# A change to a kernel

A Trainium2 kernel in Tile for eight cores. Each change is traced through the code before it is run; then its result is given, and at the end why.

## The inputs

From the reference program:

~~~python
D_MODEL = 1024
BATCH = 1
SEQ = 1024
DEPTH = 1
SB_HEADS = 8
SB_HEAD_DIM = D_MODEL // SB_HEADS
SB_WIDTH = SB_HEADS * SB_HEAD_DIM
SB_BLOCK = 128
HG_HEADS = 8
HG_KEY_DIM = 128
HG_VAL_DIM = D_MODEL // HG_HEADS
HG_KEY_WIDTH = HG_HEADS * HG_KEY_DIM
HG_VAL_WIDTH = HG_HEADS * HG_VAL_DIM
HG_CHUNK = 64
N_BRANCHES = 2
RMS_EPS = 1e-6
IN_WIDTHS = (SB_WIDTH, SB_WIDTH, SB_WIDTH, SB_WIDTH,
             HG_KEY_WIDTH, HG_KEY_WIDTH, HG_VAL_WIDTH, HG_VAL_WIDTH,
             N_BRANCHES * D_MODEL)
IN_WIDTH = sum(IN_WIDTHS)
kernel_name = "hybrid_stickbreak_hgrn2_gated"
_drawn_inputs = setup_float32
def setup_float32(seed: int = 0) -> dict:
    key = jax.random.key(0)
    ks = jax.random.split(key, 11)
    f32 = jnp.float32
    x = jax.random.normal(ks[0], (BATCH, SEQ, D_MODEL), f32)
    norm_g = 1.0 + 0.02 * jax.random.normal(ks[1], (DEPTH, D_MODEL), f32)
    w_in = jax.random.normal(ks[2], (DEPTH, D_MODEL, IN_WIDTH), f32) * D_MODEL ** -0.5
    b_gate = 0.1 * jax.random.normal(ks[3], (DEPTH, N_BRANCHES * D_MODEL), f32)
    lb_logits = 0.5 * jax.random.normal(ks[4], (DEPTH + 1, HG_HEADS, HG_KEY_DIM), f32)
    hg_norm_g = 1.0 + 0.02 * jax.random.normal(ks[5], (DEPTH, HG_HEADS, HG_VAL_DIM), f32)
    w_sb_proj = jax.random.normal(ks[6], (DEPTH, SB_WIDTH, D_MODEL), f32) * SB_WIDTH ** -0.5
    w_hg_proj = jax.random.normal(ks[7], (DEPTH, HG_VAL_WIDTH, D_MODEL), f32) * HG_VAL_WIDTH ** -0.5
    w_out = jax.random.normal(ks[8], (DEPTH, D_MODEL, D_MODEL), f32) * D_MODEL ** -0.5
    final_norm_g = 1.0 + 0.02 * jax.random.normal(ks[9], (D_MODEL,), f32)
    return {"x": x, "norm_g": norm_g, "w_in": w_in, "b_gate": b_gate, "lb_logits": lb_logits,
            "hg_norm_g": hg_norm_g, "w_sb_proj": w_sb_proj, "w_hg_proj": w_hg_proj,
            "w_out": w_out, "final_norm_g": final_norm_g}
def setup_float32(seed=0):
    import zlib
    import numpy as np
    out = dict(_drawn_inputs(seed))
    spreads = {}
    factors = {'norm_g': 4.786,
     'b_gate': 4.224,
     'lb_logits': 3.246,
     'hg_norm_g': 8.0,
     'final_norm_g': 2.849}
    for name, (base, spread) in spreads.items():
        noise = np.random.default_rng([zlib.crc32(name.encode()), seed]).standard_normal(out[name].shape)
        drawn = base * np.exp(spread * noise) if base else spread * noise
        out[name] = __import__('jax').numpy.asarray(drawn.astype(out[name].dtype))
    for name, factor in factors.items():
        out[name] = (out[name] * factor).astype(out[name].dtype)
    return out
def setup_inputs():
    return {k: jnp.asarray(v).astype(jnp.bfloat16) for k, v in setup_float32(0).items()}
~~~

## The kernel

This version passes the check below.

~~~python
import numpy as np
import ml_dtypes
from concourse import mybir, bass
from concourse.libnrt import get_dma_mask_from_physical, physical_to_logical_core_id
from concourse.kernels.custom_comms.operand import DstId, remote_transfer
F32 = mybir.dt.float32
BF = mybir.dt.bfloat16
U16 = mybir.dt.uint16
ALU = mybir.AluOpType
AF = mybir.ActivationFunctionType
PSUM = bass.MemoryType.PSUM
GROUP = [list(range(8))]
SCALE = 128.0 ** -0.5
EPS = 1e-6
NCH = 8
def input_shard_spec():
    return {}
def rank_dst(arm, r):
    lg = arm.logical - arm.logical % 8 + r
    for pnc in range(8):
        phys = (int(arm) // 8) * 8 + pnc
        if physical_to_logical_core_id(phys % 128, arm.node_id_4) == lg:
            return phys, DstId(rid=arm.pa.rid, pnc=pnc)
    raise AssertionError
def _consts():
    ident = np.eye(128, dtype=np.float32).astype(ml_dtypes.bfloat16)
    q = np.arange(128)
    neg = np.where(q[None, :] < q[:, None], 0.0, -1e30).astype(np.float32).astype(ml_dtypes.bfloat16)
    s = np.arange(128)[:, None]
    t = np.arange(128)[None, :]
    masks = [(s == t)]
    for h in (1, 2, 4, 8, 16, 32, 64):
        masks.append((s // (2 * h) == t // (2 * h)) & (s % (2 * h) < h) & (t % (2 * h) >= h))
    masks = np.stack(masks, axis=1).astype(np.uint16)
    return ident, neg, masks
def kernel(tc, ins, outs):
    nc = tc.nc
    V, S, T, P, SP = nc.vector, nc.scalar, nc.tensor, nc.gpsimd, nc.sync
    pid = SP.partition_id()
    x, w_in = ins["x"], ins["w_in"]
    ident_np, neg_np, masks_np = _consts()
    ident_d = nc.inline_tensor(ident_np, name="c_ident")
    neg_d = nc.inline_tensor(neg_np, name="c_neg")
    masks_d = nc.inline_tensor(masks_np, name="c_masks")
    with tc.sbuf_pool(name="sb", bufs=1) as sb, tc.sbuf_pool(name="wk", bufs=2) as wk, \
         tc.psum_pool(name="ps", bufs=2) as ps:
        ident = sb.tile([128, 128], BF, name="ident")
        xs = []
        for i in range(8):
            xi = sb.tile([128, 1024], BF, name=f"x{i}", tag=f"x{i}")
            xs.append(xi)
        small = sb.tile([16, 128], BF, name="small")
        wg = {}
        win = w_in[0].rearrange("(k p) c -> p k c", p=128)
        def load_group(g, name):
            t = sb.tile([128, 8, 128], BF, name=name)
            SP.dma_start(out=t[:], in_=win[:, :, bass.ds(pid * 128 + g * 1024, 128)])
            wg[name] = t
        def load_x(i):
            SP.dma_start(out=xs[i][:], in_=x[0, i * 128:(i + 1) * 128, :])
        load_x(0)
        S.dma_start(out=ident[:], in_=ident_d[:])
        S.dma_start(out=small[0:8, :], in_=ins["norm_g"][0].rearrange("(k p) -> k p", p=128))
        load_x(1)
        load_x(2)
        load_x(3)
        load_group(5, "wf")
        load_group(4, "whq")
        small2 = sb.tile([16, 128], BF, name="small2")
        SP.dma_start(out=small2[0:2, :], in_=ins["lb_logits"][:, bass.ds(pid, 1), :].rearrange("a b p -> (a b) p"))
        SP.dma_start(out=small2[2:4, :], in_=ins["b_gate"][0, bass.ds(pid * 256, 256)].rearrange("(k p) -> k p", p=128))
        SP.dma_start(out=small2[4:5, :], in_=ins["hg_norm_g"][0, bass.ds(pid, 1), :])
        load_x(4)
        load_group(0, "wq")
        load_x(5)
        load_group(1, "wk")
        load_x(6)
        load_x(7)
        masks = sb.tile([128, 8, 128], U16, name="masks")
        SP.dma_start(out=masks[:], in_=masks_d[:])
        neg = sb.tile([128, 128], BF, name="neg")
        SP.dma_start(out=neg[:], in_=neg_d[:])
        wvi = sb.tile([128, 8, 2, 128], BF, name="wvi", tag="w4a")
        SP.dma_start(out=wvi[:, :, 0, :], in_=win[:, :, bass.ds(pid * 128 + 2048, 128)])
        SP.dma_start(out=wvi[:, :, 1, :], in_=win[:, :, bass.ds(pid * 128 + 6144, 128)])
        load_group(7, "whz")
        load_group(3, "wz")
        wgate = sb.tile([128, 8, 256], BF, name="wgate", tag="w4b")
        SP.dma_start(out=wgate[:], in_=win[:, :, bass.ds(pid * 256 + 8192, 256)])
        xo = sb.tile([128, 1024], BF, name="xo", tag="x0")
        wproj = {}
        for nm in ("w_hg_proj", "w_sb_proj", "w_out"):
            t = sb.tile([128, 8, 1024], BF, name=nm)
            src = ins[nm][0].rearrange("(k p) c -> p k c", p=128)
            for hf in range(2):
                SP.dma_start(out=t[:, hf * 4:hf * 4 + 4], in_=src[:, hf * 4:hf * 4 + 4])
            wproj[nm] = t
        SP.dma_start(out=xo[:], in_=x[0, bass.ds(pid * 128, 128), :])
        gfin = sb.tile([128, 1024], BF, name="gfin", tag="x1")
        fg = ins["final_norm_g"]
        SP.dma_start(out=gfin[:], in_=fg[:].unsqueeze(0).broadcast_to([128, 1024]))
        warm = sb.tile([128, 512], BF, name="warm")
        V.memset(warm[:], 0.0)
        zero = sb.tile([128, 1], F32, name="zero")
        V.memset(zero[:], 0.0)
        wact = sb.tile([128, 1], F32, name="wact")
        S.activation(out=wact[:], in_=zero[:], func=AF.Sigmoid)
        nhalf = sb.tile([128, 8], F32, name="nhalf")
        P.memset(nhalf[:], -0.5)
        cols = sb.tile([128, 8], F32, name="cols")
        cols2 = sb.tile([128, 5], F32, name="cols2")
        lbt = sb.tile([128, 4], F32, name="lbt")
        def warm_up(n):
            wps = ps.tile([128, 512], F32, name="wps", tag="A")
            for i in range(n):
                T.matmul(wps[:], lhsT=warm[:, 0:128], rhs=warm[:], start=True, stop=True)
        def rsqrt_mean(out, sumsq, n, cnt):
            V.tensor_scalar(out=out, in0=sumsq, scalar1=1.0 / cnt, scalar2=EPS, op0=ALU.mult, op1=ALU.add)
            P.tensor_tensor(out=out, in0=out, in1=nhalf[:, 0:n], op=ALU.pow)
        hT = sb.tile([128, 8, 1024], BF, name="hT", tag="big")
        diags = []
        ss = sb.tile([128, 8, 4], F32, name="ss")
        def norm_tile(i):
            junk = wk.tile([128, 1024], BF, name="junk")
            S.activation(out=junk[:, 0:512], in_=xs[i][:, 0:512], func=AF.Square, accum_out=ss[:, i, 0:1])
            V.scalar_tensor_tensor(out=junk[:, 512:1024], in0=xs[i][:, 512:1024], scalar=1.0, in1=xs[i][:, 512:1024],
                                   op0=ALU.mult, op1=ALU.mult, accum_out=ss[:, i, 1:2])
            V.tensor_scalar(out=ss[:, i, 2:3], in0=ss[:, i, 0:1], scalar1=ss[:, i, 1:2], scalar2=1024.0 * EPS,
                            op0=ALU.add, op1=ALU.add)
            P.tensor_tensor(out=ss[:, i, 3:4], in0=ss[:, i, 2:3], in1=nhalf[:, 0:1], op=ALU.pow)
            dg = sb.tile([128, 128], BF, name=f"dg{i}")
            V.tensor_scalar(out=dg[:], in0=ident[:], scalar1=ss[:, i, 3:4], scalar2=32.0, op0=ALU.mult, op1=ALU.mult)
            diags.append(dg)
        def small_cols():
            cps = ps.tile([128, 512], F32, name="cps", tag="D")
            T.matmul(cps[:, 0:8], lhsT=small[0:8, :], rhs=ident[0:8, 0:8], start=True, stop=True)
            V.tensor_copy(out=cols[:, 0:8], in_=cps[:, 0:8])
        def small_cols2():
            cps = ps.tile([128, 512], F32, name="cps", tag="D")
            T.matmul(cps[:, 0:5], lhsT=small2[0:5, :], rhs=ident[0:5, 0:5], start=True, stop=True)
            V.tensor_copy(out=cols2[:], in_=cps[:, 0:5])
            V.tensor_tensor(out=lbt[:, 3:4], in0=cols2[:, 0:1], in1=cols2[:, 1:2], op=ALU.subtract)
            S.activation(out=lbt[:, 0:1], in_=lbt[:, 3:4], func=AF.Sigmoid)
            S.activation(out=lbt[:, 1:2], in_=lbt[:, 3:4], func=AF.Sigmoid, scale=-1.0)
            V.tensor_scalar(out=lbt[:, 2:3], in0=lbt[:, 1:2], scalar1=-1.0, scalar2=None, op0=ALU.mult)
        def transpose_half(hf):
            for k in range(8):
                tp = ps.tile([128, 512], F32, name="tp", tag="BCD"[k % 3])
                for i in range(4):
                    T.matmul(tp[:, i * 128:(i + 1) * 128], lhsT=xs[hf * 4 + i][:, k * 128:(k + 1) * 128],
                             rhs=diags[hf * 4 + i][:], start=True, stop=True)
                dst = hT[:, k, hf * 512:(hf + 1) * 512]
                if k % 2 == 0:
                    V.tensor_scalar(out=dst, in0=tp[:], scalar1=cols[:, k:k + 1], scalar2=None, op0=ALU.mult)
                else:
                    S.activation(out=dst, in_=tp[:], func=AF.Copy, scale=cols[:, k:k + 1])
        def proj(w, hf, c0=0):
            t = ps.tile([128, 512], F32, name="pj", tag="A")
            for k in range(8):
                T.matmul(t[:], lhsT=w[:, k, c0:c0 + 128], rhs=hT[:, k, hf * 512:(hf + 1) * 512],
                         start=(k == 0), stop=(k == 7))
            return t
        QK = [sb.tile([128, 2, 512], BF, name=f"QK{i}") for i in range(2)]
        Aa = [sb.tile([128, 512], F32, name=f"Aa{i}") for i in range(2)]
        Ab = [sb.tile([128, 256], F32, name=f"Ab{i}") for i in range(2)]
        def hg_fq(hf):
            t = proj(wg["wf"], hf)
            sig = wk.tile([128, 512], F32, name="sig")
            S.activation(out=sig[:], in_=t[:], func=AF.Sigmoid)
            P.tensor_scalar(out=Aa[hf][:], in0=sig[:], scalar1=lbt[:, 1:2], scalar2=lbt[:, 0:1], op0=ALU.mult, op1=ALU.add)
            V.tensor_scalar(out=QK[hf][:, 1], in0=sig[:], scalar1=lbt[:, 2:3], scalar2=lbt[:, 1:2], op0=ALU.mult, op1=ALU.add)
            t = proj(wg["whq"], hf)
            sg = wk.tile([128, 512], BF, name="sg")
            S.activation(out=sg[:], in_=t[:], func=AF.Sigmoid)
            V.tensor_tensor(out=QK[hf][:, 0], in0=t[:], in1=sg[:], op=ALU.mult)
        scf = [sb.tile([128, 4, 128], BF, name=f"scf{i}") for i in range(2)]
        for i in range(2):
            P.memset(scf[i][:], 0.0)
        def level_scores(hf, li):
            h = 0 if li == 0 else 2 ** (li - 1)
            t0 = 64 if h == 64 else 0
            t = ps.tile([128, 4, 128], F32, name="lv", tag="D")
            for c in range(4):
                o = c * 128
                T.matmul(t[:, c, t0:128], lhsT=QK[hf][:, 1, o:o + 128], rhs=QK[hf][:, 0, o + t0:o + 128], start=True, stop=True)
            if h < 32:
                V.copy_predicated(out=scf[hf][:], mask=masks[:, li, :].unsqueeze(1).broadcast_to([128, 4, 128]), data=t[:])
            else:
                for p0 in range(0, 128, 2 * h):
                    S.activation(out=scf[hf][p0:p0 + h, :, p0 + h:p0 + 2 * h], in_=t[p0:p0 + h, :, p0 + h:p0 + 2 * h], func=AF.Copy)
        cur, nxt = list(Aa), list(Ab)
        def level(hf, li):
            level_scores(hf, li)
            if li == 0:
                V.tensor_tensor(out=QK[hf][:, 0, :], in0=QK[hf][:, 0, :], in1=Aa[hf][:], op=ALU.mult)
                return
            h = 2 ** (li - 1)
            nb = 512 // (2 * h)
            a = cur[hf][:, 0:512 // h].rearrange("p (b two) -> p b two", two=2)
            q_r = QK[hf][:, 0, :].rearrange("p (b two h) -> p b two h", two=2, h=h)[:, :, 1, :]
            k_l = QK[hf][:, 1, :].rearrange("p (b two h) -> p b two h", two=2, h=h)[:, :, 0, :]
            V.tensor_tensor(out=q_r, in0=q_r, in1=a[:, :, 0:1].broadcast_to([128, nb, h]), op=ALU.mult)
            V.tensor_tensor(out=k_l, in0=k_l, in1=a[:, :, 1:2].broadcast_to([128, nb, h]), op=ALU.mult)
            V.tensor_tensor(out=nxt[hf][:, 0:nb], in0=a[:, :, 0], in1=a[:, :, 1], op=ALU.mult)
            cur[hf], nxt[hf] = nxt[hf], cur[hf]
        qT = sb.tile([128, 1024], BF, name="qT")
        kT = sb.tile([128, 1024], BF, name="kT")
        def sb_qk(hf):
            for nm, dst in (("wq", qT), ("wk", kT)):
                t = proj(wg[nm], hf)
                S.activation(out=dst[:, hf * 512:(hf + 1) * 512], in_=t[:], func=AF.Copy)
        warm_up(8)
        small_cols()
        warm_up(5)
        for i in range(4):
            norm_tile(i)
        transpose_half(0)
        small_cols2()
        hg_fq(0)
        for i in range(4, 8):
            norm_tile(i)
        sb_qk(0)
        transpose_half(1)
        hg_fq(1)
        for li in (0, 1):
            for hf in range(2):
                level(hf, li)
        sb_qk(1)
        vi = sb.tile([128, 8, 2, 128], BF, name="vi")
        for g in range(4):
            t = ps.tile([128, 2, 256], F32, name="pj", tag="A")
            for j in range(2):
                c = g * 2 + j
                for k in range(8):
                    T.matmul(t[:, j, :], lhsT=hT[:, k, c * 128:(c + 1) * 128], rhs=wvi[:, k].rearrange("p a b -> p (a b)"),
                             start=(k == 0), stop=(k == 7))
            S.activation(out=vi[:, g * 2:g * 2 + 2].rearrange("p a b c -> p a (b c)"), in_=t[:], func=AF.Copy)
        def a2a(dst, src, pat):
            with tc.collective(replica_groups=GROUP, shared_outs=[dst[:]], sems=1) as cc:
                (recv,) = cc.sems
                inc = cc.remote_dma_broadcast_einops(dst[:], src[:], remote_sem=recv, rearrange=pat)
                cc.wait_inc(recv, inc, acquire=[dst[:]])
        Sbf = sb.tile([128, 7, 128], BF, name="Sbf")
        S32 = sb.tile([128, 7, 128], F32, name="S32")
        KT = sb.tile([128, 8, 128], BF, name="KT")
        def hg_state():
            tp = ps.tile([128, 8, 128], BF, name="tpk", tag="C")
            for c in range(8):
                T.transpose(tp[:, c, :], QK[c // 4][:, 1, (c % 4) * 128:(c % 4 + 1) * 128], ident[:])
            S.activation(out=KT[:], in_=tp[:], func=AF.Copy)
            for g in range(2):
                t = ps.tile([128, 4, 128], F32, name="dS", tag="D")
                n = 4 if g == 0 else 3
                for j in range(n):
                    c = g * 4 + j
                    T.matmul(t[:, j, :], lhsT=KT[:, c, :], rhs=vi[:, c, 1, :], start=True, stop=True)
                for j in range(n):
                    c = g * 4 + j
                    if c == 0:
                        V.tensor_copy(out=S32[:, 0, :], in_=t[:, 0, :])
                    else:
                        V.scalar_tensor_tensor(out=S32[:, c, :], in0=S32[:, c - 1, :], scalar=cur[g][:, j:j + 1], in1=t[:, j, :],
                                               op0=ALU.mult, op1=ALU.add)
                    S.activation(out=Sbf[:, c, :], in_=S32[:, c, :], func=AF.Copy)
        oraw = sb.tile([128, 8, 128], BF, name="oraw", tag="x3")
        osb = sb.tile([128, 8, 128], BF, name="osb", tag="x7")
        def att_block(i):
            n = 128 * (i + 1)
            beta = wk.tile([128, 1024], BF, name="beta")
            om = wk.tile([128, 1024], F32, name="om")
            pb = wk.tile([128, 1026], BF, name="pb")
            ql = qT[:, i * 128:(i + 1) * 128]
            for c0 in range(0, n, 512):
                c1 = min(n, c0 + 512)
                z = ps.tile([128, 512], F32, name="z", tag="B")
                d0 = c1 if c1 < n else n - 128
                if d0 > c0:
                    T.matmul(z[:, 0:d0 - c0], lhsT=ql, rhs=kT[:, c0:d0], start=True, stop=True)
                if c1 == n:
                    T.matmul(z[:, d0 - c0:n - c0], lhsT=ql, rhs=kT[:, d0:n], start=True, stop=False)
                    T.matmul(z[:, d0 - c0:n - c0], lhsT=ident[:], rhs=neg[:], start=False, stop=True)
                S.activation(out=om[:, c0:c1], in_=z[:, 0:c1 - c0], func=AF.Sigmoid, scale=-SCALE)
                S.activation(out=beta[:, c0:c1], in_=z[:, 0:c1 - c0], func=AF.Sigmoid, scale=SCALE)
            V.memset(pb[:, n + 1:n + 2], 1.0)
            V.tensor_tensor_scan(out=pb[:, 1:n + 1][:, ::-1], data0=om[:, 0:n][:, ::-1],
                                 data1=zero[:, 0:1].broadcast_to([128, n]), initial=1.0, op0=ALU.mult, op1=ALU.add)
            V.tensor_tensor(out=beta[:, 0:n], in0=beta[:, 0:n], in1=pb[:, 2:n + 2], op=ALU.mult)
            tp = ps.tile([128, 8, 128], BF, name="tpw", tag="C")
            wT = wk.tile([128, 8, 128], BF, name="wT")
            for j in range(i + 1):
                T.transpose(tp[:, j, :], beta[:, j * 128:(j + 1) * 128], ident[:])
            S.activation(out=wT[:, 0:i + 1], in_=tp[:, 0:i + 1], func=AF.Copy)
            o = ps.tile([128, 128], F32, name="o", tag="D")
            for j in range(i + 1):
                T.matmul(o[:], lhsT=vi[:, j, 0, :], rhs=wT[:, j, :], start=(j == 0), stop=(j == i))
            S.activation(out=oraw[:, i, :], in_=o[:], func=AF.Copy)
        sz = sb.tile([128, 1024], BF, name="sz")
        shz = sb.tile([128, 1024], BF, name="shz")
        def silu_proj(w, dst, hf):
            t = proj(w, hf)
            sl = slice(hf * 512, hf * 512 + 512)
            sg = wk.tile([128, 512], BF, name="sg")
            S.activation(out=sg[:], in_=t[:], func=AF.Sigmoid)
            S.activation(out=dst[:, sl], in_=t[:], func=AF.Copy)
            V.tensor_tensor(out=dst[:, sl], in0=dst[:, sl], in1=sg[:], op=ALU.mult)
        for li, i in ((2, 7), (3, 6), (4, 5), (5, 4), (6, 3), (7, 2)):
            for hf in range(2):
                level(hf, li)
            att_block(i)
        hg_state()
        for i in (1, 0):
            att_block(i)
        gate = sb.tile([128, 8, 2, 128], BF, name="gate")
        gate_r = sb.tile([128, 8, 2, 128], BF, name="gate_r")
        for hv in range(2):
            for hf in range(2):
                t = proj(wgate, hf, hv * 128)
                S.activation(out=gate[:, hf * 4:hf * 4 + 4, hv, :], in_=t[:].rearrange("p (a b) -> p a b", b=128),
                             func=AF.Sigmoid, bias=cols2[:, 2 + hv:3 + hv])
        a2a(gate_r[:].rearrange("p r a b -> p r (a b)"), gate[:].rearrange("p r a b -> p r (a b)"), "R P S F -> S P R F")
        for hf in range(2):
            silu_proj(wg["whz"], shz, hf)
        hss = sb.tile([128, 8], F32, name="hss")
        hrs = sb.tile([128, 8], F32, name="hrs")
        on = sb.tile([128, 8, 128], BF, name="on")
        ohg = sb.tile([128, 8, 128], BF, name="ohg")
        for g in range(2):
            t = ps.tile([128, 4, 128], F32, name="ho", tag="D")
            for j in range(4):
                c = g * 4 + j
                T.matmul(t[:, j, :], lhsT=scf[g][:, j, :], rhs=vi[:, c, 1, :], start=True, stop=(c == 0))
                if c:
                    T.matmul(t[:, j, :], lhsT=QK[g][:, 0, j * 128:(j + 1) * 128], rhs=Sbf[:, c - 1, :], start=False, stop=True)
            for j in range(4):
                jk = wk.tile([128, 128], BF, name="jk")
                S.activation(out=jk[:], in_=t[:, j, :], func=AF.Square, accum_out=hss[:, g * 4 + j:g * 4 + j + 1])
            gs = slice(g * 4, g * 4 + 4)
            rsqrt_mean(hrs[:, gs], hss[:, gs], 4, 128.0)
            V.tensor_tensor(out=on[:, gs, :], in0=t[:], in1=hrs[:, gs].unsqueeze(2).broadcast_to([128, 4, 128]), op=ALU.mult)
            tp = ps.tile([128, 4, 128], BF, name="tpo", tag="C")
            for j in range(4):
                T.transpose(tp[:, j, :], on[:, g * 4 + j, :], ident[:])
            V.scalar_tensor_tensor(out=ohg[:, gs, :], in0=tp[:], scalar=cols2[:, 4:5],
                                   in1=shz[:].rearrange("p (c t) -> p c t", c=8)[:, gs, :], op0=ALU.mult, op1=ALU.mult)
        rhg = sb.tile([128, 8, 128], BF, name="rhg")
        a2a(rhg, ohg, "R P S F -> S P R F")
        for hf in (1, 0):
            silu_proj(wg["wz"], sz, hf)
        for hf in (1, 0):
            V.tensor_tensor(out=osb[:, hf * 4:hf * 4 + 4].rearrange("p a b -> p (a b)"),
                            in0=oraw[:, hf * 4:hf * 4 + 4].rearrange("p a b -> p (a b)"), in1=sz[:, hf * 512:hf * 512 + 512], op=ALU.mult)
        rsb = sb.tile([128, 8, 128], BF, name="rsb")
        a2a(rsb, osb, "R P S F -> S P R F")
        rsb = sb.tile([128, 8, 128], BF, name="rsb")
        a2a(rsb, osb, "R P S F -> S P R F")
        yT = sb.tile([128, 8, 128], BF, name="yT", tag="x4")
        y1 = sb.tile([128, 8, 128], BF, name="y1", tag="x5")
        y2 = sb.tile([128, 8, 128], BF, name="y2", tag="x6")
        for nm, r, y, g0 in (("w_hg_proj", rhg, y2, 4), ("w_sb_proj", rsb, y1, 0)):
            for g in range(2):
                t = ps.tile([128, 4, 128], F32, name="u", tag=(("C", "D"), ("A", "A"))[g0 == 0][g])
                for j in range(4):
                    c = g * 4 + j
                    for e in range(8):
                        T.matmul(t[:, j, :], lhsT=wproj[nm][:, e, c * 128:(c + 1) * 128], rhs=r[:, e, :],
                                 start=(e == 0), stop=(e == 7))
                gs = slice(g * 4, g * 4 + 4)
                gv = gate_r[:, g0 + g * 2:g0 + g * 2 + 2].rearrange("p a b c -> p (a b) c")
                V.tensor_tensor(out=y[:, gs, :], in0=t[:], in1=gv, op=ALU.mult)
        for g in range(2):
            gs = slice(g * 4, g * 4 + 4)
            V.tensor_tensor(out=yT[:, gs, :], in0=y1[:, gs, :], in1=y2[:, gs, :], op=ALU.add)
        res = sb.tile([128, 1024], F32, name="res", tag="w4a")
        rg = sb.tile([128, 1024], F32, name="rg", tag="w4b")
        fss = sb.tile([128, 6], F32, name="fss")
        pieces = [(0, 512), (512, 256), (768, 256)]
        for n, (c0, w) in enumerate(pieces):
            sl = slice(c0, c0 + w)
            t = ps.tile([128, 512], F32, name="pj", tag="B")
            for c in range(8):
                T.matmul(t[:, 0:w], lhsT=yT[:, c, :], rhs=wproj["w_out"][:, c, sl], start=(c == 0), stop=(c == 7))
            V.tensor_tensor(out=res[:, sl], in0=t[:, 0:w], in1=xo[:, sl], op=ALU.add)
            junk = wk.tile([128, 1024], BF, name="junk")
            S.activation(out=junk[:, 0:w], in_=res[:, sl], func=AF.Square, accum_out=fss[:, n:n + 1])
            V.tensor_tensor(out=rg[:, sl], in0=res[:, sl], in1=gfin[:, sl], op=ALU.mult)
            if n == 1:
                V.tensor_tensor(out=fss[:, 3:4], in0=fss[:, 0:1], in1=fss[:, 1:2], op=ALU.add)
        V.tensor_scalar(out=fss[:, 4:5], in0=fss[:, 3:4], scalar1=fss[:, 2:3], scalar2=1024.0 * EPS,
                        op0=ALU.add, op1=ALU.add)
        P.tensor_tensor(out=fss[:, 5:6], in0=fss[:, 4:5], in1=nhalf[:, 0:1], op=ALU.pow)
        fin = sb.tile([128, 1024], BF, name="fin", tag="x2")
        V.tensor_scalar(out=fin[:, 0:640], in0=rg[:, 0:640], scalar1=fss[:, 5:6], scalar2=32.0, op0=ALU.mult, op1=ALU.mult)
        V.tensor_scalar(out=fss[:, 4:5], in0=fss[:, 5:6], scalar1=32.0, scalar2=None, op0=ALU.mult)
        S.activation(out=fin[:, 640:1024], in_=rg[:, 640:1024], func=AF.Copy, scale=fss[:, 4:5])
        allo = sb.tile([128, 8, 1024], BF, name="allo", tag="big")
        P.memset(allo[:], 0.0)
        with tc.collective(replica_groups=GROUP, shared_outs=[allo[:]], sems=7) as cc:
            for arm in tc.SwitchCoreId([mybir.EngineType.Pool], n=128):
                me = arm.logical % 8
                phys, d = rank_dst(arm, 0)
                if me:
                    mask = get_dma_mask_from_physical(int(arm) % 128, phys % 128)
                    cc.remote_dma_fused([remote_transfer(dst_ids=[d], dma_engine_mask=mask, remote_sem=cc.sems[me - 1].sem,
                                                         src=fin[:], dst=allo[:, me])])
                else:
                    cc.wait_entry_barrier(synchronizes=[allo[:]])
                    for r in (1, 4, 2, 5, 3, 6, 7):
                        phys, d = rank_dst(arm, r)
                        mask = get_dma_mask_from_physical(phys % 128, int(arm) % 128)
                        cc.wait_inc(cc.sems[r - 1], bin(mask).count("1"), acquire=[allo[:, r]])
        SP.dma_start(out=outs[0][0, 0:128, :], in_=fin[:])
        for n, r in enumerate((1, 4, 2, 5, 3, 6, 7)):
            (SP, S)[n % 2].dma_start(out=outs[0][0, r * 128:(r + 1) * 128, :], in_=allo[:, r, :])
~~~

## The check

Each version is built for the chip and then run in the instruction-level simulator with its race detector on. The run must end, and the outputs must be finite and agree with the reference within bounds. A version can fail by a data race, a semaphore race, a deadlock, NaN or inf, wrong values, a read of memory that it has not written, or a refusal by the build. The simulator fills memory that was never written with NaN and refuses most reads of bytes that still belong to an earlier tile. Tile gives a tile its slot at its first write; tiles of one tag take their slots in the order in which the code first writes them, while other ready work may be reordered; a deadlock over slots is found when the kernel is built.

## Change 1, to the kernel above

~~~diff
--- before.py
+++ after.py
@@ -53,7 +53,7 @@
         wg = {}
         win = w_in[0].rearrange("(k p) c -> p k c", p=128)
         def load_group(g, name):
-            t = sb.tile([128, 8, 128], BF, name=name)
+            t = sb.tile([128, 8, 128], BF, name=name, tag=name)
             SP.dma_start(out=t[:], in_=win[:, :, bass.ds(pid * 128 + g * 1024, 128)])
             wg[name] = t
         def load_x(i):
@@ -227,14 +227,6 @@
                 level(hf, li)
         sb_qk(1)
         vi = sb.tile([128, 8, 2, 128], BF, name="vi")
-        for g in range(4):
-            t = ps.tile([128, 2, 256], F32, name="pj", tag="A")
-            for j in range(2):
-                c = g * 2 + j
-                for k in range(8):
-                    T.matmul(t[:, j, :], lhsT=hT[:, k, c * 128:(c + 1) * 128], rhs=wvi[:, k].rearrange("p a b -> p (a b)"),
-                             start=(k == 0), stop=(k == 7))
-            S.activation(out=vi[:, g * 2:g * 2 + 2].rearrange("p a b c -> p a (b c)"), in_=t[:], func=AF.Copy)
         def a2a(dst, src, pat):
             with tc.collective(replica_groups=GROUP, shared_outs=[dst[:]], sems=1) as cc:
                 (recv,) = cc.sems
@@ -243,6 +235,8 @@
         Sbf = sb.tile([128, 7, 128], BF, name="Sbf")
         S32 = sb.tile([128, 7, 128], F32, name="S32")
         KT = sb.tile([128, 8, 128], BF, name="KT")
+        def att_block(i):
+            att_out(i, att_scores(i))
         def hg_state():
             tp = ps.tile([128, 8, 128], BF, name="tpk", tag="C")
             for c in range(8):
@@ -264,7 +258,7 @@
                     S.activation(out=Sbf[:, c, :], in_=S32[:, c, :], func=AF.Copy)
         oraw = sb.tile([128, 8, 128], BF, name="oraw", tag="x3")
         osb = sb.tile([128, 8, 128], BF, name="osb", tag="x7")
-        def att_block(i):
+        def att_scores(i):
             n = 128 * (i + 1)
             beta = wk.tile([128, 1024], BF, name="beta")
             om = wk.tile([128, 1024], F32, name="om")
@@ -285,6 +279,8 @@
             V.tensor_tensor_scan(out=pb[:, 1:n + 1][:, ::-1], data0=om[:, 0:n][:, ::-1],
                                  data1=zero[:, 0:1].broadcast_to([128, n]), initial=1.0, op0=ALU.mult, op1=ALU.add)
             V.tensor_tensor(out=beta[:, 0:n], in0=beta[:, 0:n], in1=pb[:, 2:n + 2], op=ALU.mult)
+            return beta
+        def att_out(i, beta):
             tp = ps.tile([128, 8, 128], BF, name="tpw", tag="C")
             wT = wk.tile([128, 8, 128], BF, name="wT")
             for j in range(i + 1):
@@ -303,23 +299,32 @@
             S.activation(out=sg[:], in_=t[:], func=AF.Sigmoid)
             S.activation(out=dst[:, sl], in_=t[:], func=AF.Copy)
             V.tensor_tensor(out=dst[:, sl], in0=dst[:, sl], in1=sg[:], op=ALU.mult)
-        for li, i in ((2, 7), (3, 6), (4, 5), (5, 4), (6, 3), (7, 2)):
+        def lv2(li):
             for hf in range(2):
                 level(hf, li)
-            att_block(i)
+        lv2(2)
+        b7 = att_scores(7)
+        lv2(3)
+        for g in range(4):
+            t = ps.tile([128, 2, 256], F32, name="pj", tag="A")
+            for j in range(2):
+                c = g * 2 + j
+                for k in range(8):
+                    T.matmul(t[:, j, :], lhsT=hT[:, k, c * 128:(c + 1) * 128], rhs=wvi[:, k].rearrange("p a b -> p (a b)"),
+                             start=(k == 0), stop=(k == 7))
+            S.activation(out=vi[:, g * 2:g * 2 + 2].rearrange("p a b c -> p a (b c)"), in_=t[:], func=AF.Copy)
+        att_out(7, b7)
+        lv2(4)
+        att_block(6)
+        lv2(5)
+        att_block(5)
+        lv2(6)
+        lv2(7)
         hg_state()
-        for i in (1, 0):
-            att_block(i)
-        gate = sb.tile([128, 8, 2, 128], BF, name="gate")
-        gate_r = sb.tile([128, 8, 2, 128], BF, name="gate_r")
-        for hv in range(2):
-            for hf in range(2):
-                t = proj(wgate, hf, hv * 128)
-                S.activation(out=gate[:, hf * 4:hf * 4 + 4, hv, :], in_=t[:].rearrange("p (a b) -> p a b", b=128),
-                             func=AF.Sigmoid, bias=cols2[:, 2 + hv:3 + hv])
-        a2a(gate_r[:].rearrange("p r a b -> p r (a b)"), gate[:].rearrange("p r a b -> p r (a b)"), "R P S F -> S P R F")
+        att_block(4)
         for hf in range(2):
             silu_proj(wg["whz"], shz, hf)
+        att_block(3)
         hss = sb.tile([128, 8], F32, name="hss")
         hrs = sb.tile([128, 8], F32, name="hrs")
         on = sb.tile([128, 8, 128], BF, name="on")
@@ -342,17 +347,35 @@
                 T.transpose(tp[:, j, :], on[:, g * 4 + j, :], ident[:])
             V.scalar_tensor_tensor(out=ohg[:, gs, :], in0=tp[:], scalar=cols2[:, 4:5],
                                    in1=shz[:].rearrange("p (c t) -> p c t", c=8)[:, gs, :], op0=ALU.mult, op1=ALU.mult)
-        rhg = sb.tile([128, 8, 128], BF, name="rhg")
-        a2a(rhg, ohg, "R P S F -> S P R F")
+        att_block(2)
+        att_block(1)
+        att_block(0)
+        gate = sb.tile([128, 8, 2, 128], BF, name="gate")
+        gate_r = sb.tile([128, 8, 2, 128], BF, name="gate_r")
+        for hv in range(2):
+            for hf in range(2):
+                t = proj(wgate, hf, hv * 128)
+                S.activation(out=gate[:, hf * 4:hf * 4 + 4, hv, :], in_=t[:].rearrange("p (a b) -> p a b", b=128),
+                             func=AF.Sigmoid, bias=cols2[:, 2 + hv:3 + hv])
+        a2a(gate_r[:].rearrange("p r a b -> p r (a b)"), gate[:].rearrange("p r a b -> p r (a b)"), "R P S F -> S P R F")
         for hf in (1, 0):
             silu_proj(wg["wz"], sz, hf)
         for hf in (1, 0):
             V.tensor_tensor(out=osb[:, hf * 4:hf * 4 + 4].rearrange("p a b -> p (a b)"),
                             in0=oraw[:, hf * 4:hf * 4 + 4].rearrange("p a b -> p (a b)"), in1=sz[:, hf * 512:hf * 512 + 512], op=ALU.mult)
+        rhg = sb.tile([128, 8, 128], BF, name="rhg")
+        a2a(rhg, ohg, "R P S F -> S P R F")
         rsb = sb.tile([128, 8, 128], BF, name="rsb")
         a2a(rsb, osb, "R P S F -> S P R F")
         rsb = sb.tile([128, 8, 128], BF, name="rsb")
         a2a(rsb, osb, "R P S F -> S P R F")
+        land = {}
+        for r, tag in ((1, "wf"), (2, "whq"), (3, "wq"), (4, "wk"), (5, "whz")):
+            land[r] = sb.tile([128, 1024], BF, name=f"land{r}", tag=tag)
+        l67 = sb.tile([128, 2, 1024], BF, name="land67", tag="w4a")
+        land[6], land[7] = l67[:, 0], l67[:, 1]
+        for r in (1, 2, 3, 4, 6, 7, 5):
+            P.memset(land[r][:], 0.0)
         yT = sb.tile([128, 8, 128], BF, name="yT", tag="x4")
         y1 = sb.tile([128, 8, 128], BF, name="y1", tag="x5")
         y2 = sb.tile([128, 8, 128], BF, name="y2", tag="x6")
@@ -370,8 +393,8 @@
         for g in range(2):
             gs = slice(g * 4, g * 4 + 4)
             V.tensor_tensor(out=yT[:, gs, :], in0=y1[:, gs, :], in1=y2[:, gs, :], op=ALU.add)
-        res = sb.tile([128, 1024], F32, name="res", tag="w4a")
-        rg = sb.tile([128, 1024], F32, name="rg", tag="w4b")
+        rr = sb.tile([128, 2, 1024], F32, name="rr", tag="big")
+        res, rg = rr[:, 0], rr[:, 1]
         fss = sb.tile([128, 6], F32, name="fss")
         pieces = [(0, 512), (512, 256), (768, 256)]
         for n, (c0, w) in enumerate(pieces):
@@ -392,22 +415,20 @@
         V.tensor_scalar(out=fin[:, 0:640], in0=rg[:, 0:640], scalar1=fss[:, 5:6], scalar2=32.0, op0=ALU.mult, op1=ALU.mult)
         V.tensor_scalar(out=fss[:, 4:5], in0=fss[:, 5:6], scalar1=32.0, scalar2=None, op0=ALU.mult)
         S.activation(out=fin[:, 640:1024], in_=rg[:, 640:1024], func=AF.Copy, scale=fss[:, 4:5])
-        allo = sb.tile([128, 8, 1024], BF, name="allo", tag="big")
-        P.memset(allo[:], 0.0)
-        with tc.collective(replica_groups=GROUP, shared_outs=[allo[:]], sems=7) as cc:
+        with tc.collective(replica_groups=GROUP, shared_outs=[land[r][:] for r in range(1, 6)] + [l67[:]], sems=7) as cc:
             for arm in tc.SwitchCoreId([mybir.EngineType.Pool], n=128):
                 me = arm.logical % 8
                 phys, d = rank_dst(arm, 0)
                 if me:
                     mask = get_dma_mask_from_physical(int(arm) % 128, phys % 128)
                     cc.remote_dma_fused([remote_transfer(dst_ids=[d], dma_engine_mask=mask, remote_sem=cc.sems[me - 1].sem,
-                                                         src=fin[:], dst=allo[:, me])])
+                                                         src=fin[:], dst=land[me][:])])
                 else:
-                    cc.wait_entry_barrier(synchronizes=[allo[:]])
+                    cc.wait_entry_barrier(synchronizes=[land[r][:] for r in range(1, 8)])
                     for r in (1, 4, 2, 5, 3, 6, 7):
                         phys, d = rank_dst(arm, r)
                         mask = get_dma_mask_from_physical(phys % 128, int(arm) % 128)
-                        cc.wait_inc(cc.sems[r - 1], bin(mask).count("1"), acquire=[allo[:, r]])
+                        cc.wait_inc(cc.sems[r - 1], bin(mask).count("1"), acquire=[land[r][:]])
         SP.dma_start(out=outs[0][0, 0:128, :], in_=fin[:])
         for n, r in enumerate((1, 4, 2, 5, 3, 6, 7)):
-            (SP, S)[n % 2].dma_start(out=outs[0][0, r * 128:(r + 1) * 128, :], in_=allo[:, r, :])
+            (SP, S)[n % 2].dma_start(out=outs[0][0, r * 128:(r + 1) * 128, :], in_=land[r][:])
~~~

### Trace

1. The diff, hunk by hunk.
 - `load_group` gains `tag=name`: tags wf, whq, wq, wk, whz, wz.
 - The `vi` loop (PSUM tag A, reads `hT`, `wvi`) leaves its old place.
 - `att_block` becomes `att_scores` (PSUM B; wk beta/om/pb) plus `att_out` (PSUM C and D; `wT`).
 - The level/attention schedule is rewritten, with the `vi` loop between `lv2(3)` and `att_out(7, b7)`.
 - `hg_state` follows `lv2(7)`, and blocks 4 to 0 are spread among the later work.
 - The gate block and its a2a move after `att_block(0)`. The `rhg` a2a moves after `osb`.
 - New `land1..5` go on tags wf, whq, wq, wk, whz, and `land67` on w4a, all zeroed by Pool.
 - `res`/`rg` become halves of `rr` on tag big. `allo` goes away.
 - The last collective and the output DMAs use `land`.

2. Does `tag=name` alter sharing in the pool with bufs=1? The six weights carry distinct names and stay live together, so each needs its own slot before and after. With one shared slot, `wf` would have to be released before `whq` is written, although both are read in `hg_fq(1)`. Distinct tags keep one slot each, before and after.

3. Is every block and level still run once? Levels: 0 and 1 in the unchanged loop, then 2, 3, 4, 5, 6, 7. Attention: 7 (split), 6, 5, 4, 3, 2, 1, 0. `oraw[:, i, :]` is therefore written for i = 0..7 before `osb` reads it. `att_block` is defined before `att_scores`, but its body looks the names up when called, and the first call, `att_block(6)`, comes after both definitions.

4. Who writes `vi` before its first read? The loop writes g=0 (c=0,1), g=1 (2,3), g=2 (4,5), g=3 (6,7). The first reader is `att_out(7, b7)` with j=0..7, directly after the loop. The next is `hg_state` with `vi[:, c, 1, :]`, then `ho`. `att_scores(7)` reads only `qT`, `kT`, `ident`, `neg`, `zero`. All reads follow the writes, so Tile's tracked dependencies order them.

5. Can `b7` be overwritten while it waits? `beta` has two wk slots. Between `att_scores(7)` and `att_out(7, b7)` stand `lv2(3)` and the `vi` loop, and neither makes a wk `beta`. Block 6 takes slot 1, and block 5 needs slot 0 back, which the transposes of `att_out(7)` free earlier in the code. `om` and `pb` end inside `att_scores`. No cycle appears.

6. PSUM: tags A, B, C, D with two banks each make 8 banks. In the `vi` loop each `t` is 2·256·4 = 2048 bytes, one bank. For j=0 eight matmuls finish the group, then j=1 starts with `start=True`. By the Trainium skill's PSUM page that clears the bits of the whole bank in the quadrants written but leaves the data, and the j=0 group is already complete, so its sum stands. The `ACTIVATE` reads after both. `lv` (D), `z` (B), `tpw` (C), `o` (D), `tpk` (C), `dS` (D), `ho` (D), `tpo` (C) are each drained before a third tile of that tag is required. At no point does a drain need a later tile of its own tag.

7. Does `hg_state` see the right state? It reads `QK[..][:, 1]` and `cur[g][:, j:j+1]`. At li=7, h=64, nb=4, so `cur` holds 4 products, one per 128-chunk. Both halves have run in `lv2(7)` when `hg_state` is called. `scf` also is complete before `ho`. `shz` is written by `silu_proj(wg["whz"], ...)` before `ohg` reads it.

8. Tag reuse for `land`. `wf` and `whq` are last read in `hg_fq(1)`, `wq` and `wk` in `sb_qk(1)`, `whz` in the silu loop, and `wvi` in the `vi` loop. All stand earlier than the memsets. Sizes: weight 8·128·2 = 2048 bytes against 1024·2 = 2048; `wvi` 8·2·128·2 = 4096 against 2·1024·2 = 4096. No slot grows. The Pool memsets go to SBUF, which that engine may write.

9. Tag big: `hT` is 16384 bytes, `rr` 2·1024·4 = 8192. The last `hT` reads are the gate projections and `silu_proj(wg["wz"], ...)`, both before `rr`'s first write in the `w_out` loop. `allo`, formerly the third user, is gone. The view `res = rr[:, 0]` is [128,1024], and `res[:, sl]` takes 512, 256, 256 columns, so every column of `res` and `rg` is written before `fin` reads `rg`. `w4b` simply keeps `wgate`.

10. Are the moved collectives consistent? Every core runs the same order: gate, rhg, rsb, rsb, then the final one. `gate` needs `cols2` and `hT`, both present. `ohg` is complete before its exchange, and `rhg` is received before the `w_hg_proj` matmuls. `osb` is filled for hf=1 and 0 before both `rsb` exchanges. `rsb` still has two tiles on one tag, and the readers use the second.

11. Can a peer's write reach `land` on rank 0 before its memset or an old weight read? `shared_outs` lists `land1..5` and all of `l67`, so the collective's readiness covers each destination tile, and each memset is an earlier access to them. Rank 0 waits with `wait_entry_barrier(synchronizes=[land[r][:] ...])` for r=1..7. Entries 6 and 7 are the two halves of `l67`, which together are the shared tile. The old code likewise acquired slices `allo[:, r]` of a shared whole. First trip r=1: `sems[0]`, `land[1]`. Middle r=5: `sems[4]`, `land[5]`. Last r=7: `sems[6]`, `l67[:, 1]`. The sender uses `sems[me - 1]` and `land[me][:]`, which match. Slicing a view again with `[:]` also occurs in `a2a`, whose gate argument is a rearranged view. How the builder checks a `synchronizes` list of seven entries is not printed.

12. Final DMAs: each reads `land[r]`, zeroed on every rank and on rank 0 acquired after the matching wait. Rows r·128 onward go out for r=1..7, and `fin` supplies rows 0 to 127. No unwritten byte is read, and the row set is complete.

13. Weighing: no certain fault was met. The riskiest new access is the remote write into the recycled weight slots, closed by `shared_outs=[land[r][:] for r in range(1, 6)] + [l67[:]]` together with the earlier memsets. The remaining doubt is builder treatment of the longer lists. The forecast is a pass.

Verdict before the run: it passes the check (chance of passing: 83 in 100).

### Result

The version passed the check.

## Why change 1 passed

A near version read memory that it had not written, or went out of bounds:

~~~text
concourse.bass_interp.WorkerFailure: Worker process crashed during simulation: 1 (exit code 1), 2 (exit code 1), 3 (exit code 1), 4 (exit code 1), 5 (exit code 1), 6 (exit code 1), 7 (exit code 1), 8 (exit code 1)
Worker 1 raised RuntimeError: Attempt to read data for sbuf tensor vi_487 (id: 71) accessed memory that's uninitialized
(The other workers' errors are in this exception's `raised`, and on stderr.)
~~~

From that version to this one:

~~~diff
--- before.py
+++ after.py
@@ -236,4 +236,6 @@
         S32 = sb.tile([128, 7, 128], F32, name="S32")
         KT = sb.tile([128, 8, 128], BF, name="KT")
+        def att_block(i):
+            att_out(i, att_scores(i))
         def hg_state():
             tp = ps.tile([128, 8, 128], BF, name="tpk", tag="C")
@@ -257,5 +259,5 @@
         oraw = sb.tile([128, 8, 128], BF, name="oraw", tag="x3")
         osb = sb.tile([128, 8, 128], BF, name="osb", tag="x7")
-        def att_block(i):
+        def att_scores(i):
             n = 128 * (i + 1)
             beta = wk.tile([128, 1024], BF, name="beta")
@@ -278,4 +280,6 @@
                                  data1=zero[:, 0:1].broadcast_to([128, n]), initial=1.0, op0=ALU.mult, op1=ALU.add)
             V.tensor_tensor(out=beta[:, 0:n], in0=beta[:, 0:n], in1=pb[:, 2:n + 2], op=ALU.mult)
+            return beta
+        def att_out(i, beta):
             tp = ps.tile([128, 8, 128], BF, name="tpw", tag="C")
             wT = wk.tile([128, 8, 128], BF, name="wT")
@@ -300,5 +304,5 @@
                 level(hf, li)
         lv2(2)
-        att_block(7)
+        b7 = att_scores(7)
         lv2(3)
         for g in range(4):
@@ -310,4 +314,5 @@
                              start=(k == 0), stop=(k == 7))
             S.activation(out=vi[:, g * 2:g * 2 + 2].rearrange("p a b c -> p a (b c)"), in_=t[:], func=AF.Copy)
+        att_out(7, b7)
         lv2(4)
         att_block(6)
~~~

The place most easily broken is `vi`. Change 1 moves the loop that fills it from before `hg_state` is defined to between `lv2(3)` and `lv2(4)`, while block 7 still starts right after level 2, and so now ahead of the loop. The matmul `T.matmul(o[:], lhsT=vi[:, j, 0, :], ...)` takes j = 0..7 for block 7, so it needs all four trips, g = 0..3, of the `vi` loop.

Tile follows the order of the code: a read written before the write gets no dependency on it. The near version had `att_block(7)` ahead of the loop, so its output matmuls stood before any write of `vi`. Its message says just that: a read of `vi_487` "accessed memory that's uninitialized".

Here `b7 = att_scores(7)` does the part that reads, besides its own tiles, only `qT`, `kT`, `ident`, `neg` and `zero`, and `return beta` carries its result across the loop. `att_out(7, b7)` then stands after the last `S.activation(out=vi[...])`, so each read has its write in front. `beta` survives the wait, because its slot is freed only after the transposes of `att_out(7, b7)`. The rule that a read of unwritten memory fails comes from the check and the message.

The trace in hindsight. The forecast was right. Step 4 decided it: all writes of `vi` precede `att_out(7, b7)`; step 5 covered the held `beta`.

Step 4 is false in "The next is `hg_state`": after `att_out(7, b7)` the next readers are `att_block(6)` and `att_block(5)`, whose `att_out` reads `vi` for j = 0..6 and 0..5. Its "then `ho`" likewise skips `att_block(4)` and `att_block(3)`, which read `vi` between `hg_state` and `ho`; all of these readers still follow the loop. Step 9 is false in "`allo`, formerly the third user": tag big formerly had two, `hT` and `allo`.

Step 11 left open how the builder takes the list of seven entries in `synchronizes`; the pass settles that it is accepted in this form. No run on a chip is printed.

To carry over. When a producer loop is moved later past consumers that are called through a helper, look inside the helper for every read of the produced tile and check that the call that holds the read comes after the loop's last write.
